# A change to a kernel

A Trainium2 kernel in raw Bass. Each change is traced through the code before it is run; then its result is given, and at the end why.

## The inputs

From the reference program:

~~~python
D_MODEL = 2048
BATCH = 1
SEQ = 256
DEPTH = 1
MIX_WIDTH = D_MODEL
ATTN_WIDTH = MIX_WIDTH // 2
SSM_WIDTH = MIX_WIDTH - ATTN_WIDTH
ATTN_HEAD_DIM = 128
ATTN_HEADS = ATTN_WIDTH // ATTN_HEAD_DIM
MOBA_BLOCK = 256
MOBA_TOPK = 3
Q_CHUNK = 32
SSM_HEAD_DIM = 64
SSM_HEADS = SSM_WIDTH // SSM_HEAD_DIM
SSM_GROUPS = 2
SSM_HEADS_PER_GROUP = SSM_HEADS // SSM_GROUPS
SSM_STATE = 128
SSM_CONV = 4
SSD_CHUNK = 128
XBC_WIDTH = SSM_WIDTH + 2 * SSM_GROUPS * SSM_STATE
IN_COLS = 3 * ATTN_WIDTH + SSM_WIDTH + XBC_WIDTH + SSM_HEADS
SPLIT_POINTS = (ATTN_WIDTH, 2 * ATTN_WIDTH, 3 * ATTN_WIDTH,
                3 * ATTN_WIDTH + SSM_WIDTH, 3 * ATTN_WIDTH + SSM_WIDTH + XBC_WIDTH)
D_FF = 5632
FFN_CONV = 3
EPS = 1e-6
N_META = 16
CONV_W = D_MODEL // 2
N_CONV_GROUPS = 16
CONV_K = 3
RWKV_W = D_MODEL // 2
HEAD_N = 64
N_RWKV_HEADS = RWKV_W // HEAD_N
DECAY_LORA = 96
AAA_LORA = 96
GATE_LORA = 256
FFN_K = 3
RMS_EPS = 1e-6
GN_EPS = 64e-5
DECAY_SCALE = math.exp(-0.5)
def setup_inputs(seed=0):
    out = dict(first_inputs(seed))
    for name, value in second_inputs(seed + 1).items():
        if name != "x":
            out[name + "_2"] = value
    return out
def setup_inputs(seed=0):
    import zlib
    import numpy as np
    out = dict(_drawn_inputs(seed))
    spreads = {}
    factors = {'q_norm_w': 8.0,
     'k_norm_w': 8.0,
     'ssm_norm_w': 3.129,
     'norm2_w': 3.046,
     'ffn_conv_b': 3.011,
     'w_decay_up_2': 126.365,
     'a_up_2': 4.12,
     'a0_2': 3.118,
     'k_k_2': 200.0,
     'k_a_2': 8.184,
     'ln_x_w_2': 200.0,
     'ln_x_b_2': 200.0,
     'meta_tokens_2': 3.142,
     'g_pre_mix_2': 4.021,
     'r_k_2': 7.415,
     'g_post_mix_2': 7.663,
     'g_pre_ffn_2': 5.379,
     'g_post_ffn_2': 7.916,
     'w0_2': 8.0}
    for name, (base, spread) in spreads.items():
        noise = np.random.default_rng([zlib.crc32(name.encode()), seed]).standard_normal(out[name].shape)
        drawn = base * np.exp(spread * noise) if base else spread * noise
        out[name] = __import__('jax').numpy.asarray(drawn.astype(out[name].dtype))
    for name, factor in factors.items():
        out[name] = (out[name] * factor).astype(out[name].dtype)
    return out
~~~

## The kernel

This version passes the check below. Parts that the changes do not touch are left out, as marked.

~~~python
import math
from contextlib import ExitStack
import concourse.bass as bass
from concourse import mybir
ALU = mybir.AluOpType
ACT = mybir.ActivationFunctionType
F32 = mybir.dt.float32
F32R = mybir.dt.float32r
AX_X = mybir.AxisListType.X
P = 128
BIG = 1.0e30
class Semaphores:
# ... lines 13 to 21 left out
    def at(self, name, again=0):
        return self.sem, again * len(self.names) + (self.start + self.names.index(name) + 1)
# ... lines 24 to 37 left out
):
# ... lines 39 to 75 left out
    S = Semaphores(nc)
    landed = [S[f"raw_landed_{j}"] for j in range(NSLOT)]
    rw_pe = [Tally(S[f"rw_tensor_{x}"], "scores l2 l2t tbt l4 l4t p2m l8 p3m ta p4m tk lp pn tv tm akv "
                                        "tr tb um step0 step1 step2") for x in range(2)]
# ... lines 80 to 94 left out
        before = int(name[1]) if what in ("sq", "add", "ss") else HI_NORMS.index(name)
# ... lines 96 to 111 left out
        at = sum(r[1] for r in rows)
# ... lines 113 to 228 left out
    for at, names in enumerate((("l2", "l2t", "l4", "l4t"), ("l8", "lp", "pn", "tt"))):
# ... lines 230 to 292 left out
        table, ends, at, want = [], [], 0, 0
# ... lines 294 to 341 left out
    with nc.Block() as block:
# ... lines 343 to 569 left out
        def _(act):
# ... lines 571 to 897 left out
            hi_group(u + 16)
            low_out(Z_B, c_a0, 8)
            def kk_square(q):
                act.wait_ge(S["kk_scaled"], 2 * q + 2)
                act.activation(scratch(q), M["kk_cur"][:], ACT.Square).then_inc(S["kk_sq"], 1)
            def kk_root(q):
                act.wait_ge(S["kk_max"], q + 1)
                act.activation(scratch(q), scratch(q), ACT.Ln).then_inc(S["kk_root"], 1)
                act.wait_ge(S["kk_root"], 2 * q + 1)
                act.activation(scratch(q), scratch(q), ACT.Exp, scale=-0.5) \
                    .then_inc(S["kk_root"], 1)
            uc = u + 20
            uo = stream.unit0["out2"]
            def decay_exp(dst, src, t, sign):
                act.activation(Z[:, dst, t], Z[:, src, t], ACT.Exp, scale=sign * DECAY) \
                    .then_inc(S["decay_exp"], 1)
            first, others = slice(0, 2), slice(2, RW)
            kk_square(0)
            act.wait_ge(S["decay_prev"], 1)
            decay_exp(Z_A, Z_A, first, -1)
            decay_exp(Z_K, Z_R, first, 1)
            decay_exp(Z_R, Z_R, first, -1)
            hi(uc, 0)
            kk_root(0)
            hi(uc + 1, 1)
            act.dma_start(M["w_low"][:], g_up_2.rearrange("(a p) n -> p a n", p=P)) \
                .then_inc(S["low_landed"], 16)
            act.wait_ge(S["decay_prev"], 2)
            decay_exp(Z_A, Z_A, others, -1)
            hi(uc + 2, 2)
            decay_exp(Z_K, Z_R, others, 1)
            hi(uc + 3, 3)
            decay_exp(Z_R, Z_R, others, -1)
            for n in range(4, BEFORE_LOOP):
                hi(uc + n, n % 4)
            now = [0]
            def until(slot):
                while now[0] < slot:
                    yield
            def gn_square(q):
                act.wait_ge(S["gn_centred"], q + 1)
                act.activation(M["t2"][:], heads(Z_A, q), ACT.Square).then_inc(S["gn_sq"], 1)
            def gn_root(q):
                act.wait_ge(S["gn_used"], q + 1)
                act.activation(M["t2"][:], M["t2"][:], ACT.Ln).then_inc(S["gn_root"], 1)
                act.wait_ge(S["gn_root"], 2 * q + 1)
                act.activation(M["t2"][:], M["t2"][:], ACT.Exp, scale=-0.5) \
                    .then_inc(S["gn_root"], 1)
            def kk_roots():
                for q in range(1, 4):
                    yield from until(K_SQUARE[q])
                    kk_square(q)
                    yield from until(K_ROOT[q])
                    kk_root(q)
            def gn_roots():
                for q in range(3):
                    yield from until(G_BEGIN[q] + 2)
                    gn_square(q)
                    yield from until(G_ROOT[q])
                    gn_root(q)
            def conv_hi(tiles):
                y = y_conv(tiles.start, tiles.stop - tiles.start)
                act.activation(MIX_HI[:, tiles], y[:, :, TC3], ACT.Copy) \
                    .then_inc(S["mix_hi"], 1)
            def first_conv_hi():
                yield from until(LAST_UNIT_0 + 1)
                act.wait_ge(S["cv_done"], 2)
                act.wait_ge(S["unit_used"], uo - 3)
                conv_hi(slice(0, 4))
            side = [kk_roots(), gn_roots(), first_conv_hi()]
            def serve():
                for n, s in HI_SLOT.items():
                    if s == now[0]:
                        hi(uc + n, n % 4)
                for steps in side:
                    next(steps, None)
                now[0] += 1
            def stage(x, i, st):
                pe_at, dve_at, done_at = rw_pe[x].at, rw_dve[x].at, S[f"rw_scalar_{x}"]
                if st == 1:
                    act.wait_ge(*dve_at("l2_out", i))
                    act.activation(M["l2t"][0:RB], four(4, P), ACT.Copy).then_inc(done_at, 1)
                    act.wait_ge(*pe_at("tbt", i))
                    act.activation(M["b_tok"][0:RB], psum[0:RB, 7, 0:256], ACT.Copy) \
                        .then_inc(done_at, 1)
                elif st == 2:
                    act.wait_ge(*dve_at("p2", i))
                    act.activation(M["l4"][0:RB], four(4, 0), ACT.Copy).then_inc(done_at, 1)
                elif st == 3:
                    act.wait_ge(*dve_at("p3", i))
                    act.activation(M["l8"][0:RB], four(4, 0), ACT.Copy).then_inc(done_at, 1)
                    act.activation(M["rhs"][0:RB, :, 0:64],
                                   psum[0:RB, 4, 256:512].rearrange("p (h k) -> p h k", k=64),
                                   ACT.Copy).then_inc(done_at, 1)
                elif st == 5:
                    act.wait_ge(*dve_at("lp", i))
                    act.activation(M["pn"][0:RB], four(4, P), ACT.Copy).then_inc(done_at, 1)
                    act.activation(M["kv_tok"][0:RB, 1], psum[0:RB, 4, 256:512], ACT.Copy) \
                        .then_inc(done_at, 1)
                elif st == 6:
                    act.wait_ge(*dve_at("t", i))
                    act.activation(M["rhs"][0:RB, :, 64:P],
                                   psum[0:RB, 4, P:P + 256].rearrange("p (h k) -> p h k", k=64),
                                   ACT.Copy).then_inc(done_at, 1)
# ... lines 1002 to 1008 stand in the diff
            assert now[0] == N_SLOT
            for n, s in HI_SLOT.items():
                if s >= N_SLOT:
                    hi(uc + n, n % 4)
            act.wait_ge(S["cv_done"], 4)
            conv_hi(slice(4, 8))
            hi(uo + 4, 0)
            hi(uo + 5, 1)
            gn_square(3)
            hi(uo + 6, 2)
            hi(uo + 7, 3)
            act.wait_ge(S["gn_done"], 3)
            act.activation(MIX_HI[:, 8:14], Z[:, Z_A, 0:6, PAD + T0 - LEAD:RT], ACT.Copy) \
                .then_inc(S["mix_hi"], 1)
            hi(uo + 8, 0)
            hi(uo + 9, 1)
            gn_root(3)
            hi(uo + 10, 2)
            hi(uo + 11, 3)
            hi_group(uo + 12)
            act.wait_ge(S["gn_done"], 4)
            act.activation(MIX_HI[:, 14:16], Z[:, Z_A, 6:8, PAD + T0 - LEAD:RT], ACT.Copy) \
                .then_inc(S["mix_hi"], 1)
            go = stream.group0["out2"]
            hi_group(uo + 16)
            for d in range(8):
                if d < 7:
                    hi(uo + 20 + 2 * d, 2 * d % 4)
                    hi(uo + 21 + 2 * d, (2 * d + 1) % 4)
                if d == 1:
                    act.activation(head_par[:, 3:4], ones[:, 0:1], ACT.Sqrt) \
                        .then_inc(S["root_table"], 1)
                mixed, sq, n = M["mixed"], M["squares2"], T3
                if d % 2 == 0 and d < 6:
                    continue
                if d == 7:
                    act.wait_ge(S["last_column"], 2)
                    act.activation(sq[:, 6, 0:n], mixed[:, 14, TC3], ACT.Square) \
                        .then_inc(S["mix_sq"], 1)
                    hi(uo + 34, 2)
                    act.wait_ge(S["evicted"], go + 16)
                    act.activation(sq[:, 7, 0:n], mixed[:, 15, TC3], ACT.Square) \
                        .then_inc(S["mix_sq"], 1)
                    continue
                act.wait_ge(S["evicted"], go + 9 + d)
                if d < 6:
                    t = slice(2 * d - 2, 2 * d + 2)
                    half = sq[:, 0:4, 0:n] if d == 1 else sq[:, 4:8, 0:n]
                    if d == 5:
                        act.wait_ge(S["mix_add"], 1)
                else:
                    t = slice(2 * d, 2 * d + 2)
                    half = sq[:, 2 * d - 8:2 * d - 6, 0:n]
                    act.wait_ge(S["mix_add"], 2)
                act.activation(half, mixed[:, t, TC3], ACT.Square).then_inc(S["mix_sq"], 1)
                act.wait_ge(S["mix_sq"], (d + 1) // 2 if d < 6 else d - 2)
                for k in range(t.start, t.stop):
                    act.activation(mixed[:, k, TC3], mixed[:, k, TC3], ACT.Identity,
                                   scale=col(c_postmix + k)).then_inc(S["mix_scaled"], 1)
            act.wait_ge(*norm_at("n3", "ss", 1))
            act.wait_ge(S["root_table"], 2)
            act.activation(rstd[:, 0:T3], psum[:, 7, 0:T3], ACT.Sqrt, scale=1.0 / D,
                           bias=head_par[:, 5:6]).then_inc(S["post_norm"], 1)
            act.wait_ge(S["mix_sq"], 6)
            for k in (14, 15):
                act.activation(M["mixed"][:, k, TC3], M["mixed"][:, k, TC3], ACT.Identity,
                               scale=col(c_postmix + k)).then_inc(S["mix_scaled"], 1)
            hi(uo + 35, 3)
            u = stream.unit0["ffn2"]
            def tiles_hi(g):
                for k in range(4 * g, 4 * g + 4):
                    act.wait_ge(S["post"], 4 + g if g else k + 1)
                    act.activation(MIX_HI[:, k], resid[:, k, TC3], ACT.Identity,
                                   scale=col(c_preffn + k)).then_inc(S["norm_hi"], 1)
            def pre_square(j):
                if j >= 2:
                    act.wait_ge(S["pre_add"], j - 1)
                half = M["squares2"][:, 0:4] if j == 0 else M["squares2"][:, 4:8]
                if j == 0:
                    act.wait_ge(*norm_at("n3", "ss", 1))
# ... lines 1089 to 1108 left out
        def _(dve):
# ... lines 1110 to 1877 left out
                    yield from until(GE[f"c{q}"] + 1)
                    dve.wait_ge(S["evicted"], gc + LOOP_IN2.index(f"c{q}") + 1)
                    dve.tensor_tensor(gate_c[:, :, TCS], gate_c[:, :, TCS], over(rstd[:, TCS], 1, 2),
                                      ALU.mult).then_inc(S["cv_step"], 1)
                    yield from until(GE[f"h{q}"] + 1)
                    dve.wait_ge(S["evicted"], gc + LOOP_IN2.index(f"h{q}") + 1)
                    yield from conv_taps(q)
            def y_of(q):
                return heads(Z_A, q)[:, :, PAD:RT]
            def gn_centre(q):
                b = 2 if q < 3 else 4
                dve.wait_ge(S["gn_mean"], q + 1)
                dve.scalar_tensor_tensor(out=y_of(q), in0=psum[:, b:b + 2, 0:T2], scalar=-1.0 / 64,
                                         in1=y_of(q), op0=ALU.mult, op1=ALU.add) \
                    .then_inc(S["gn_centred"], 1)
            def gn_variance(q):
                b = 2 if q < 3 else 4
                dve.wait_ge(S["gn_ss"], q + 1)
                dve.tensor_scalar(M["t2"][:], psum[:, b:b + 2, 0:RT], 1.0 / 64, GN_EPS, ALU.mult,
                                  ALU.add).then_inc(S["gn_used"], 1)
            def gn_scale(q):
                dve.wait_ge(S["gn_root"], 2 * q + 2)
                link(dve.tensor_tensor(heads(Z_A, q), heads(Z_A, q), M["t2"][:], ALU.mult))
                yield
                for j in (2 * q, 2 * q + 1):
                    y = Z[:, Z_A, j]
                    link(dve.tensor_scalar(y, y, col(c_lnw + j), col(c_lnb + j), ALU.mult, ALU.add))
                yield
                dve.wait_ge(S["bonus_made"], q + 1)
                link(dve.tensor_tensor(y_of(q), y_of(q), bonus[:, 2 * q:2 * q + 2, PAD:RT], ALU.add))
            def gn_gate(q):
                b = 2 if q < 2 else 6
                dve.wait_ge(S["gate_made"], q + 1)
                dve.tensor_tensor(y_of(q), y_of(q), psum[:, b:b + 2, 0:T2], ALU.mult) \
                    .then_inc(S["gn_done"], 1)
            def group_norms():
                for q in range(3):
                    yield from until(G_BEGIN[q] + 1)
                    gn_centre(q)
                    yield from until(G_BEGIN[q] + 3)
                    gn_variance(q)
                    yield from until(G_ROOT[q] + 1)
                    yield from gn_scale(q)
                    yield
                    if q < 2:
                        gn_gate(q)
            def conv_lo(n, tiles):
                dve.wait_ge(S["mix_hi"], 4 + n)
                y = y_conv(tiles.start, tiles.stop - tiles.start)
                dve.tensor_tensor(MIX_LO[:, tiles], y[:, :, TC3],
                                  MIX_HI[:, tiles].bitcast(F32), ALU.subtract) \
                    .then_inc(S["mix_lo"], 1)
            def first_conv_lo():
                yield from until(LAST_UNIT_0 + 2)
                conv_lo(0, slice(0, 4))
            side = [scan_inputs(), convs(), group_norms(), first_conv_lo()]
            def serve():
                for n, s in LO_SLOT.items():
                    if s == now[0]:
                        lo(uc + n, n % 4)
                if now[0] in GROUP_END and now[0] >= PRE:
                    leave_loop(GROUP_END.index(now[0]))
                for steps in side:
                    for _ in range(3 if now[0] < PRE else 2):
                        next(steps, None)
                if now[0] in GROUP_END and now[0] < PRE:
                    leave_loop(GROUP_END.index(now[0]))
                now[0] += 1
            def stage(x, i, st):
                q, tt = 2 * (i // 3) + x, i % 3
                pe_at, own_at, done_at = rw_pe[x].at, rw_dve[x].at, S[f"rw_vector_{x}"]
                state = M[STATE[x]]
                steps = psum[:, STEP_BANK:STEP_BANK + 3]
                if st == 0:
                    if tt == 0:
                        if i:
                            dve.wait_ge(S[f"rw_end_{x}"], i)
                        dve.memset(state[:], 0.0).then_inc(S[f"rw_s_{x}"], 1)
                    dve.wait_ge(*pe_at("scores", i))
                    masked(x, "ldt", 5, AT_LT, "m_ldt", 0)
                    masked(x, "ld", 5, AT_L, "m_ld")
                    masked(x, "lo", 5, AT_L, "m_lo")
                    masked(x, RBT[x], 5, AT_LT, "m_r", 1)
                    masked(x, "akt", 5, AT_KA, "m_a", 0)
                    masked(x, RKT[x], 5, AT_KA, "m_r", 1)
                    dve.wait_ge(*own_at("ldt", i))
                    dve.tensor_tensor(M["p"][0:RB], M["ldt"][0:RB], over(M["ident32"][0:RB], 1, 4),
                                      ALU.add).then_inc(done_at, 1)
                elif st == 1:
                    dve.wait_ge(*pe_at("l2t", i))
                    dve.tensor_copy(M["l2"][0:RB], four(4, 0)).then_inc(done_at, 1)
                elif st == 2:
                    dve.wait_ge(*pe_at("p2m", i))
                    dve.tensor_copy(M["l4t"][0:RB], four(4, P)).then_inc(done_at, 1)
                    dve.tensor_tensor(M["p"][0:RB], four(4, 2 * P), M["p"][0:RB], ALU.add) \
                        .then_inc(done_at, 1)
                elif st == 3:
                    dve.wait_ge(*pe_at("ta", i))
                    dve.wait_ge(*own_at("p2", i))
                    dve.tensor_tensor(M["p"][0:RB], four(4, P), M["p"][0:RB], ALU.add) \
                        .then_inc(done_at, 1)
                elif st == 4:
                    dve.wait_ge(*pe_at("tk", i))
                    dve.wait_ge(*own_at("p3", i))
                    dve.tensor_tensor(M["p"][0:RB], four(4, 0), M["p"][0:RB], ALU.add) \
                        .then_inc(done_at, 1)
                    dve.tensor_copy(M["kv_tok"][0:RB, 0], psum[0:RB, 4, P:P + 256]) \
                        .then_inc(done_at, 1)
                elif st == 5:
                    dve.wait_ge(*pe_at("tv", i))
                    dve.tensor_copy(M["lp"][0:RB], four(4, 0)).then_inc(done_at, 1)
                elif st == 6:
                    dve.wait_ge(*pe_at("akv", i))
                    dve.wait_ge(*rw_act[x].at("pn", i))
                    dve.tensor_tensor(M["tt"][0:RB], four(4, 0), M["pn"][0:RB], ALU.add) \
                        .then_inc(done_at, 1)
                elif st == 7:
                    dve.wait_ge(*pe_at("tb", i))
                    dve.tensor_copy(M["trb"][0:RB], psum[0:RB, 5, 0:AT_TB + 256]) \
                        .then_inc(done_at, 1)
                elif st == 8:
                    dve.wait_ge(*pe_at("um", i))
                    dve.tensor_tensor(
                        ru[:].rearrange("k p (c t) -> k p c t", t=RC),
                        steps[:, :, AT_RU:AT_RU + 64].rearrange("k c (p t) -> k p c t", p=2),
                        heads(Z_R, q)[:, :, RB * tt:RB * tt + RB].rearrange(
                            "k p (c t) -> k p c t", t=RC), ALU.add).then_inc(done_at, 1)
                    dve.tensor_tensor(
                        mt[:], steps[:, :, AT_MT:AT_MT + 128].rearrange("k c (p j) -> k c p j", p=2),
                        over(over(M["ident64"][:], 1, 2), 1, 3), ALU.add).then_inc(done_at, 1)
                else:
                    c = st - 9
                    dve.wait_ge(*pe_at(f"step{c}", i))
                    w = M["wc"][:, 2 * q:2 * q + 2, 3 * tt + c:3 * tt + c + 1]
                    dve.tensor_tensor(
                        state[:],
                        steps[:, c, AT_ST:AT_ST + 128].rearrange("k (p j) -> k p j", p=2),
                        w.to_broadcast([P, 2, 64]), ALU.mult).then_inc(S[f"rw_s_{x}"], 1)
                    if c == 2:
                        dve.tensor_copy(
                            heads(Z_A, q)[:, :, RB * tt:RB * tt + RB].rearrange(
                                "k p (c t) -> k p c t", t=RC),
                            steps[:, :, AT_Y:AT_Y + 64].rearrange("k c (p t) -> k p c t", p=2)) \
                            .then_inc(S[f"rw_end_{x}"], 1)
# ... lines 2022 to 2028 stand in the diff
            assert now[0] == N_SLOT
            for steps in side:
                at_once(steps)
            for n, s in LO_SLOT.items():
                if s >= N_SLOT:
                    lo(uc + n, n % 4)
            mixed = M["mixed"]
            u, g0 = stream.unit0["out2"], stream.group0["out2"]
            conv_lo(1, slice(4, 8))
            gn_centre(3)
            gn_gate(2)
            def out_half(n, next_units):
                i, b = divmod(n, 2)
                leave(u + 4 * i + 3 + b, (g0 + n) % 2, mixed[:, 2 * n:2 * n + 2, TC3], T3,
                      how="copied")
                for k in range(2):
                    lo(next_units + k, 2 * b + k)
            def mixed_lo(n, tiles):
                dve.wait_ge(S["mix_hi"], 4 + n)
                dve.tensor_tensor(MIX_LO[:, 8 + tiles.start:8 + tiles.stop],
                                  Z[:, Z_A, tiles, PAD + T0 - LEAD:RT],
                                  MIX_HI[:, 8 + tiles.start:8 + tiles.stop].bitcast(F32),
                                  ALU.subtract).then_inc(S["mix_lo"], 1)
            out_half(0, u + 4)
            out_half(1, u + 6)
            gn_variance(3)
            mixed_lo(2, slice(0, 6))
            out_half(2, u + 8)
            out_half(3, u + 10)
            at_once(gn_scale(3))
            gn_gate(3)
            out_half(4, u + 12)
            out_half(5, u + 14)
            mixed_lo(3, slice(6, 8))
            out_half(6, u + 16)
            out_half(7, u + 18)
            with dve.Fori(0, 3) as i:
                for b in range(2):
                    leave(u + 4 * i + (18 + 2 * b), (g0 + b) % 2,
                          mixed[:, bass.ds(4 * i + 2 * b, 2), TC3], T3, how="added")
                    for k in range(2):
                        lo(u + 4 * i + (20 + 2 * b + k), 2 * b + k)
            leave(u + 30, g0 % 2, mixed[:, 12:14, TC3], T3, how="added")
            lo(stream.unit0["ffn2"], 0)
            lo(stream.unit0["ffn2"] + 1, 1)
            dve.wait_ge(S["root_table"], 1)
            dve.memset(head_par[:, 5:6], EPS).then_inc(S["root_table"], 1)
            last = 2 * ((g0 + 1) % 2)
            dve.wait_ge(S["last_column"], 1)
            dve.tensor_tensor(mixed[:, 14, TC3], psum[:, last, 0:T3], mixed[:, 14, TC3], ALU.add) \
                .then_inc(S["last_column"], 1)
            dve.wait_ge(S["unit_used"], u + 32)
            dve.tensor_tensor(mixed[:, 15, TC3], psum[:, last + 1, 0:T3], mixed[:, 15, TC3],
                              ALU.add).then_inc(S["evicted"], 1)
            u = stream.unit0["ffn2"]
            lo(u + 2, 2)
            dve.wait_ge(S["post_norm"], 1)
            dve.reciprocal(rstd[:, 0:T3], rstd[:, 0:T3]).then_inc(S["post_norm"], 1)
            dve.wait_ge(S["post_norm"], 2)
            sq = M["squares2"]
            def scaled(g):
                dve.wait_ge(S["mix_scaled"], 4 * g + 4)
                m = mixed[:, 4 * g:4 * g + 4, TC3]
                link(dve.tensor_tensor(m, m, over(rstd[:, 0:T3], 1, 4), ALU.mult))
            def tile_post(k):
                dve.wait_ge(S["mix_scaled"], k + 1)
                m = mixed[:, k, TC3]
                link(dve.tensor_tensor(m, m, rstd[:, 0:T3], ALU.mult))
                dve.tensor_tensor(resid[:, k, TC3], resid[:, k, TC3], m, ALU.add) \
                    .then_inc(S["post"], 1)
            def added(g):
                t = slice(4 * g, 4 * g + 4)
                dve.tensor_tensor(resid[:, t, TC3], resid[:, t, TC3], mixed[:, t, TC3], ALU.add) \
                    .then_inc(S["post"], 1)
            def tiles_lo(g):
                norm_lo("n4", c_preffn, TC3, range(4 * g, 4 * g + 4))
            def pre_add(j):
                dve.wait_ge(S["pre_sq"], j + 1)
                if j > 1:
                    dve.wait_ge(S["pre_add"], j - 1)
# ... lines 2109 to 2138 left out
        def _(pe):
# ... lines 2140 to 2666 left out
            def early(x, i, st, j):
# ... lines 2668 to 2670 left out
                if st == 0:
# ... lines 2672 to 2694 left out
                elif st == 1:
                    pe.wait_ge(*dve_at("rkt", i))
                    if together:
                        pe.wait_ge(*rw_dve[1 - x].at("t", j))
                        pe.wait_ge(*rw_act[1 - x].at("rhs_v", j))
                    each_tile(done, M["ldt"], tile_of("ld"), 4, 0)
                    each_tile(done, M["ld"], tile_of("ldt"), 4, P)
                    turned(done, q, tt, Z_B, 7, 0)
                elif st == 2:
                    pe.wait_ge(*act_at("l2t_out", i))
                    pe.wait_ge(*dve_at("l2_out", i))
                    each_tile(done, M["l2t"], tile_of("l2"), 4, 0)
                    each_tile(done, M["l2"], tile_of("l2t"), 4, P)
                    each_tile(done, M["l2"], tile_of("p"), 4, 2 * P)
                elif st == 3:
                    pe.wait_ge(*act_at("l4_out", i))
                    pe.wait_ge(*dve_at("p2", i))
                    each_tile(done, M["l4t"], tile_of("l4"), 4, 0)
                    each_tile(done, M["l4"], tile_of("p"), 4, P)
                    turned(done, q, tt, Z_A, 4, 256)
                elif st == 4:
                    pe.wait_ge(*act_at("rhs_a", i))
                    pe.wait_ge(*dve_at("p3", i))
                    each_tile(done, M["l8"], tile_of("p"), 4, 0)
                    turned(done, q, tt, Z_K, 4, P)
                else:
                    pe.wait_ge(*dve_at("kv_k", i))
                    if tt == 0:
                        pe.wait_ge(S["v_made"], 2 * q + 2)
                    each_tile(done, M["lo"], tile_of("p"), 4, 0)
                    each_tile(done, M["p"], lambda s, h: M["ident32"][s], 4, P)
                    turned(done, q, tt, Z_V, 4, 256)
            def late(x, i, st, j):
                q, tt = 2 * (i // 3) + x, i % 3
                dve_at, act_at, done = rw_dve[x].at, rw_act[x].at, S[f"rw_tensor_{x}"]
                together = 0 <= j < 6
                if st == 6:
                    pe.wait_ge(*dve_at("lp", i))
                    pe.wait_ge(*act_at("kv_v", i))
                    each_tile(done, M["lp"], tile_of("pn"), 4, 0)
                    each_tile(done, M["akt"], lambda s, h: kv[s, 1, 64 * h:64 * h + 64], 4, P, 64)
                elif st == 7:
                    pe.wait_ge(*dve_at("t", i))
                    if together:
                        pe.wait_ge(*rw_dve[1 - x].at("rkt", j))
                    each_tile(done, M["tt"], tile_of(RBT[x]), 5, 0)
                    each_tile(done, M["tt"], lambda s, h: b_tok[s, 64 * h:64 * h + 64], 5, AT_TB, 64)
                elif st == 8:
                    pe.wait_ge(*dve_at("trb", i))
                    pe.wait_ge(*act_at("rhs_v", i))
                    if together:
                        pe.wait_ge(*rw_act[1 - x].at("b_tok", j))
                    by_head(rhs_part(0), t_rbt, AT_RU, RC, True, True)
                    by_head(rhs_part(0), t_b, AT_MT, 64, False, True).then_inc(done, 1)
                else:
                    c, state = st - 9, M[STATE[x]]
                    if c == 0:
                        pe.wait_ge(*dve_at("mt", i))
                        by_head(t_b, rhs_part(1), AT_ST, 64)
                        by_head(tok(kv, 0), tok(kv, 1), AT_ST, 64)
                    pe.wait_ge(S[f"rw_s_{x}"], 10 * (i // 3) + 1 + 3 * tt + c)
                    if c == 2:
                        by_head(rhs_part(1), t_rbt, AT_Y, RC, chunks=(1,))
                        by_head(tok(kv, 1), tile_of(RKT[x]), AT_Y, RC, chunks=(1,))
                    for p in range(2):
                        for e in range(2):
                            at = AT_Y + RC * p
                            pe.matmul(psum[halfp[e], STEP_BANK + c, at:at + RC], state[halfp[e], p],
                                      ru[halfp[e], p, RC * c:RC * c + RC], start=False, stop=True,
                                      skip_group_check=True)
                    for p in range(2):
                        for e in range(2):
                            at = AT_ST + 64 * p
                            mm = pe.matmul(psum[halfp[e], STEP_BANK + c, at:at + 64],
                                           mt[halfp[e], c, p], state[halfp[e], p], start=False,
                                           stop=True, skip_group_check=True)
                    mm.then_inc(done, 1)
                    if c == 1:
                        by_head(rhs_part(1), t_rbt, AT_Y, RC, chunks=(0, 2))
                        by_head(tok(kv, 1), tile_of(RKT[x]), AT_Y, RC, chunks=(0, 2))
            for _ in range(PRE):
                fill()
            for g in range(STAGES):
# ... lines 2778 to 2787 stand in the diff
            pe.wait_ge(S["evicted"], g0)
            pe.wait_ge(S["gn_used"], 3)
            pe.wait_ge(S["mix_lo"], 4)
            for i in range(4):
                for j in range(2):
                    for b in range(2):
                        if j == 0:
                            bank_free(g0 + 2 * i + b)
                        unit(u + 4 * i + 2 * j + b, 2 * j + b, (g0 + b) % 2, MIX_HI, MIX_LO,
                             4 * j, T3, j == 0, j == 1)
                    if i == 0 and j == 0:
                        gn_gate(2)
                        gn_mean(3)
                        pe.wait_ge(S["mix_lo"], 5)
                if i == 0:
                    gn_gate(3)
                    gn_squares(3)
            pe.wait_ge(S["mix_lo"], 7)
            with pe.Fori(0, 3) as i:
                out_units(u + 4 * i + 16, g0 + 2 * i + 8, (MIX_HI, MIX_LO), T3, 1, g0 % 2)
            half_group(u + 28, g0 + 14, 0, (MIX_HI, MIX_LO), T3, 1, g0 % 2)
            bank_free(g0 + 15)
            for c in range(2):
                for j in range(2):
                    pe.wait_ge(S["lo_done"], u + 31 + j)
                    for r in range(RK):
                        out_ = psum[:, 2 * ((g0 + 1) % 2) + c, 0:T3]
                        at = 256 * r + P * c
                        wh, wl = w_hi[:, 2 + j, at:at + P], w_lo[:, 2 + j, at:at + P]
                        k = 8 + 4 * j + r
                        xh, xl = MIX_HI[:, k], MIX_LO[:, k]
                        pe.matmul(out_, wh, xh, start=j == 0 and r == 0, stop=False)
                        pe.matmul(out_, wh, xl, start=False, stop=False)
                        mm = pe.matmul(out_, wl, xh, start=False, stop=j == 1 and r == RK - 1)
                    if c == 1:
                        mm.then_inc(S["unit_used"], 1)
                if c == 0:
                    mm.then_inc(S["last_column"], 1)
            pe.wait_ge(S["mix_add"], 4)
            pe.matmul(psum[:, 7, 0:T3], ones[:], ss_part[:, 0:T3], start=True, stop=False)
            for k in range(4, 8):
                pe.wait_ge(S["mix_sq"], max(4, k - 1))
                mm = pe.matmul(psum[:, 7, 0:T3], ones[:], M["squares2"][:, k, 0:T3], start=False,
                               stop=k == 7)
            mm.then_inc(S["norm_ss"], 1)
            for _ in range(WARM):
                pe.matmul(psum[:, 6, 0:P], ones[:], ident[:], start=True, stop=True)
            ffn("ffn2", "n4", T3, (MIX_HI, MIX_LO), True)
_INS = [
    "x", "norm1_w", "w_in", "q_norm_w", "k_norm_w", "ssm_conv_w", "ssm_conv_b", "dt_bias", "a_log",
    "d_skip", "ssm_norm_w", "w_out", "norm2_w", "w_up", "ffn_conv_w", "ffn_conv_b", "w_down",
    "meta_tokens_2", "g_pre_mix_2", "w_in_2", "conv_w_2", "mu_rwkv_2", "w_decay_up_2", "w0_2",
    "a_up_2", "a0_2", "g_up_2", "k_k_2", "k_a_2", "r_k_2", "ln_x_w_2", "ln_x_b_2", "w_out_2",
    "g_post_mix_2", "g_pre_ffn_2", "w_gate_up_2", "conv_ffn_2", "w_down_2", "g_post_ffn_2",
]
def kernel(**inputs):
    import numpy as np
    from concourse import bacc
    from concourse.bass_utils import run_bass_kernel_spmd
    nc = bacc.Bacc("TRN2", target_bir_lowering=False, num_devices=1)
    arrays, args = {}, []
    for name in _INS:
        a = np.ascontiguousarray(inputs[name])
        arrays[f"in_{name}"] = a
        args.append(nc.dram_tensor(f"in_{name}", a.shape, mybir.dt.from_np(a.dtype),
                                   kind="ExternalInput").ap())
    x = arrays["in_x"]
    out = nc.dram_tensor("out_x", x.shape, mybir.dt.from_np(x.dtype), kind="ExternalOutput").ap()
    two_blocks(nc, *args, out)
    got = run_bass_kernel_spmd(nc, [arrays], core_ids=[0])
    return got.results[0]["out_x"]
~~~

## The check

Each version is built for the chip and then run in the instruction-level simulator with its race detector on. The run must end, and the outputs must be finite and agree with the reference within bounds. A version can fail by a data race, a semaphore race, a deadlock, NaN or inf, wrong values, a read of memory that it has not written, or a refusal by the build. The simulator fills memory that was never written with NaN and refuses most reads of bytes that still belong to an earlier tile. The race detector takes semaphore waits and drains, with what follows from them, as order. Queue order serves between TensorE's matmuls and transposes, except in the row-tile case below; on another engine it does not order a compute instruction's write after an earlier compute instruction's read, whatever the distance. It also counts as data races, when nothing orders them, two engines on one PSUM bank and 32-partition quadrant, reads included; two matmuls from different row tiles of one tiling mode into one bank and quadrant; and two Pool instructions in which different Q7 cores both read or both write the same 16 partitions, the cores being counted from each operand's start partition. A wait on an engine's compute instruction covers its earlier compute instructions. Most reads of SBUF or PSUM bytes last written under another tensor's name are refused, padding included.

## Change 1, to the kernel above

~~~diff
--- before.py
+++ after.py
@@ -1002,7 +1002,7 @@
             for _ in range(PRE):
                 serve()
             for g in range(STAGES):
-                for x in ((1, 0) if g % 12 < 6 else (0, 1)):
+                for x in ((0, 1) if g % 12 < 6 else (1, 0)):
                     if 0 <= g - 6 * x < 72:
                         stage(x, *divmod(g - 6 * x, 12))
                 serve()
@@ -2022,7 +2022,7 @@
             for _ in range(PRE):
                 serve()
             for g in range(STAGES):
-                for x in ((1, 0) if g % 12 < 6 else (0, 1)):
+                for x in ((0, 1) if g % 12 < 6 else (1, 0)):
                     if 0 <= g - 6 * x < 72:
                         stage(x, *divmod(g - 6 * x, 12))
                 serve()
@@ -2778,10 +2778,10 @@
                 x = g // 6 % 2
                 i, st = divmod(g - 6 * x, 12)
                 j, st_late = divmod(g - 6 * (1 - x), 12)
+                if 0 <= i < 6:
+                    early(x, i, st, j)
                 if 0 <= j < 6:
                     late(1 - x, j, st_late, i)
-                if 0 <= i < 6:
-                    early(x, i, st, j)
                 fill()
             assert now[0] == N_SLOT
             u, g0 = stream.unit0["out2"], stream.group0["out2"]
~~~

### Trace

1. The diff, hunk by hunk.
 - Hunk 1 (act) and hunk 2 (dve): for `g % 12 < 6` the order of `stage` goes from x = 1, 0 to x = 0, 1, and the reverse for the other half. The touched buffers are M["l2t"], M["b_tok"], M["rhs"], M["kv_tok"], M["akt"], M["p"] and others, with the per-stream semaphores `rw_scalar_x` and `rw_vector_x`.
 - Hunk 3 (pe): `early(x, ...)` moves before `late(1 - x, ...)`. It touches PSUM banks 4, 5, 7 and the step banks, and `rw_tensor_x`.

2. Which stage pairs meet. At g = 0..5, x = 0 and j = -1, so only `early` runs on PE. At g = 6, `x = g // 6 % 2` is 1, (i, st) = (0, 0) and (j, st_late) = (0, 6). Thus early stage s of one stream always sits beside late stage s + 6 of the other. On act and dve at g = 6, `g % 12 < 6` is false, so the new order is x = 1 (stage 0), then x = 0 (stage 6). All three queues now put early first, so they agree with one another.

3. Does the swap create a cycle of waits? At g = 6, dve stage 0 waits `pe_at("scores", 0)` for stream 1, issued first on PE. Then PE's late 6 waits `dve_at("lp", 0)` and `act_at("kv_v", 0)` of stream 0, both from stage 5 at g = 5. Early 1 at g = 7 waits `rw_dve[1 - x].at("t", j)` and `rhs_v`, made by stage 6 at g = 6. Late 7 waits `rkt` of the other stream, from stage 0 at g = 6, and late 8 waits `b_tok` from stage 1 at g = 7. Each printed wait looks to an earlier g or an earlier entry of the same g. The body of early stage 0 (lines 2672 to 2694) is left out; no printed line shows a cycle.

4. Do the PSUM banks stay ordered? Bank 4: late 6 follows the stage 5 reads through `lp` and `kv_v` (`pn` precedes `kv_v` on act). Early 1 is guarded by `t` and `rhs_v`. Bank 5: late 7 writes after `rkt`, the last masked read of the scores, when both streams are live; late 8 then waits `trb` before the other stream's next scores. These hold, as far as the printed lines go.

5. Are the single-copy SBUF tiles safe? At late 6 PE reads `each_tile(done, M["akt"], ...)`. At stage 0 dve writes `masked(x, "akt", 5, AT_KA, "m_a", 0)`. The name carries no stream, unlike `RBT[x]` and `RKT[x]`, so both streams share one tile. `masked` receives no item index.
 - Old order at g = 6: PE issues stream 0's akv matmuls, then stream 1's scores; dve waits for scores before overwriting akt. A wait on a compute instruction covers its engine's earlier compute instructions, and the Trainium skill's TensorE page states that matmuls start and complete in program order, so the read preceded the write.
 - New order: PE issues scores, then akv. dve is released by scores and writes akt for stream 1, while akv for stream 0 may still be waiting or running.

6. Does any other line order that pair? dve's wait for `pe_at("akv", i)` is in stage 6, now behind stage 0 on dve. PE's late 6 waits only stream 0's `lp` and `kv_v`, neither of which follows or precedes the akt write usefully: both were incremented by stage 5. So nothing puts the read before the write, nor the write before the read. The write also holds the wrong stream's values for that read.

7. The next pair, g = 7. Early 1 issues `turned(done, q, tt, Z_B, 7, 0)`, act then waits `tbt` and writes M["b_tok"] for stream 1. PE's late 7 reads `b_tok[s, 64 * h:64 * h + 64]` for stream 0, now issued after tbt. No wait of act covers it: a second unordered pair of the same form.

8. A third place, g = 11: early 5 releases act's write of `M["kv_tok"][0:RB, 1]` after `tv`, while late 11 still reads `tok(kv, 1)` in `by_head(tok(kv, 1), tile_of(RKT[x]), AT_Y, RC, chunks=(1,))`. Formerly late 11 preceded tv. This read is now uncovered as well. At g = 10, kv_tok part 0 is last read at late 9, so dve's stage 4 write stays ordered behind `tk`.

9. Weighing. Stream semaphores keep one producer each and their per-stream order, so no semaphore race appears; shapes and operands are unchanged. The akt conflict at g = 6 follows from the printed waits on every schedule, and wrong values would be its consequence. A deadlock would need a wait hidden in early stage 0. The forecast is a data race on M["akt"] between the dve write and the TensorE read.

Verdict before the run: it fails with a data race (chance of passing: 3 in 100).

### Result

The version failed with a data race.

~~~text
RaceCondition: Single-core race (core 0)
WRITE(akt) without proper synchronization with prior op READ(akt) which is PE instruction #10660, but this WRITE is only synchronized with PE instructions through #10647.
Prior Instruction I-12468 :  PE Matmult out=[dt.float32@psum_set+2176:[[4096, 32], [1, 64]]] in=[dt.float32@kv_tok_set+256:[[512, 32], [1, 64]], dt.float32@akt_set:[[128, 32], [1, 32]]] start_tensor_calc=True stop_tensor_calc=True tile_size=(32, 32) tile_position=(0, 0) 
Current Instruction I-5304 : DVE TensorTensor out=[dt.float32@akt_set:[[128, 96], [32, 2], [64, 2], [1, 32]]] in=[dt.float32@psum_set+2752:[[4096, 96], [512, 2], [64, 2], [1, 32]], dt.float32@m_a_set:[[32, 96], [0, 2], [0, 2], [1, 32]]] op=AluOpType.mult  update:S[rw_vector_1]++1
~~~

## Trying a fix

Step 5: DVE's akt write (I-5304, `rw_vector_1`) is ordered only through PE #10647, before akv's read #10660 (I-12468). Hunk 3 put scores first. Each overwrite needs the other stream's akv; steps 7 and 8 likewise require tb and step2. These waits keep early first.

~~~diff
--- before.py
+++ after.py
@@ -979,4 +979,6 @@
                     act.activation(M["l2t"][0:RB], four(4, P), ACT.Copy).then_inc(done_at, 1)
                     act.wait_ge(*pe_at("tbt", i))
+                    if i - 1 + x >= 0:
+                        act.wait_ge(*rw_pe[1 - x].at("tb", i - 1 + x))
                     act.activation(M["b_tok"][0:RB], psum[0:RB, 7, 0:256], ACT.Copy) \
                         .then_inc(done_at, 1)
@@ -993,4 +995,6 @@
                     act.wait_ge(*dve_at("lp", i))
                     act.activation(M["pn"][0:RB], four(4, P), ACT.Copy).then_inc(done_at, 1)
+                    if i - 1 + x >= 0:
+                        act.wait_ge(*rw_pe[1 - x].at("step2", i - 1 + x))
                     act.activation(M["kv_tok"][0:RB, 1], psum[0:RB, 4, 256:512], ACT.Copy) \
                         .then_inc(done_at, 1)
@@ -1959,4 +1963,6 @@
                     masked(x, "lo", 5, AT_L, "m_lo")
                     masked(x, RBT[x], 5, AT_LT, "m_r", 1)
+                    if i - 1 + x >= 0:
+                        dve.wait_ge(*rw_pe[1 - x].at("akv", i - 1 + x))
                     masked(x, "akt", 5, AT_KA, "m_a", 0)
                     masked(x, RKT[x], 5, AT_KA, "m_r", 1)
@@ -2780,4 +2786,6 @@
                 j, st_late = divmod(g - 6 * (1 - x), 12)
                 if 0 <= i < 6:
+                    if st == 0 and i:
+                        pe.wait_ge(S[f"rw_end_{x}"], i)
                     early(x, i, st, j)
                 if 0 <= j < 6:
~~~

The other stream's item is i - 1 + x, and its awaited matmuls need only results from earlier g, so no printed cycle appears. DVE now runs stage 5 before stage 11, so `lp` no longer covers the step-bank reads; the `rw_end` wait guards the next scores, perhaps redundantly. The left-out early stage 0 and group-norm producers remain the risk. A pass is likely. Chance of passing: 82 in 100.

The patched version passed the check.

The pass confirms that the four hunks together remove the reported race with no deadlock; the patched version was not run on a chip, and no hunk was tested alone. The `akv`, `tb` and `step2` waits cure the three tile hazards and keep early first. The `rw_end` wait guesses at left-out lines: no message asked for it, so it may be more order than needed.

## Why change 1 failed

Before the change akv preceded scores on PE, and by the check's rule a wait on an engine's compute instruction covers its earlier compute instructions; so dve's wait for `scores` protected the overwrite. dve's stage 6, with its own wait for `akv`, also came before stage 0 at g = 6. Hunk 3 moved scores ahead of akv and hunk 2 moved stage 6 behind stage 0, so neither wait put the read first any longer. The rule is the check's; the swapped order is the code's. A wait on the other stream's last reading matmul is a completion wait and puts the read before the overwrite again. A chip could compute wrong values (not run): the Trainium skill's architecture page says engines run in parallel unless a semaphore orders them, so akv could read stream 1's values.

The trace in hindsight. Steps 5 and 6 decided it. The result bears out the forecast on `M["akt"]`, and since the patched version passes, no cycle hides in the left-out body of `early` stage 0 under the new order with these waits. Steps 7 and 8 named `b_tok` at g = 7 and part 1 of `kv_tok` at g = 11; no message names them, as the one printed reports only `akt`, but the waits on `tb` and `step2` close both. Step 3 and step 4 rested partly on left-out lines of `early` stage 0. Step 4 also passed over dve's stage 11 reads of the step banks. In the old order dve ran stage 11 before stage 5, and late 6 waited for `lp` ahead of the next scores on PE; the change took that cover away. The value of `STEP_BANK` and the waits of `early` stage 0 are not printed, so whether a fault followed there is open.

To carry over. When two streams' work is swapped on a queue, list every tile and PSUM bank that the streams share, and check that each overwrite by another engine is still ordered after the other stream's last read: by a wait on that read, on a later compute instruction or drain of its engine, or on work that follows either.
